# A change to a kernel

A Trainium2 kernel in Tile for eight cores. Each change is traced through the code before it is run; then its result is given, and at the end why.

## The inputs

From the reference program:

~~~python
D_MODEL = 1024
BATCH = 1
SEQ = 512
DEPTH = 2
MEM_LEN = 256
HEAD_DIM = 64
DA_HEADS = 4
DA_V_DIM = 2 * HEAD_DIM
GQ_HEADS = 8
GQ_KV_HEADS = 2
GQ_REP = GQ_HEADS // GQ_KV_HEADS
MX_HEADS = 4
MX_HEAD_DIM = 128
BRANCH_W = 512
N_BRANCHES = 3
GRID_W = 64
ROPE_THETA = 10000.0
Q_BLOCK = 128
NORM_EPS = 1e-6
N_GROUPS = 4
EXPERTS_PER_GROUP = 8
N_EXPERTS = N_GROUPS * EXPERTS_PER_GROUP
TOP_K = 2
D_EXPERT = 512
MOE_BLOCK = 128
IN_WIDTHS = (DA_HEADS * 2 * HEAD_DIM,
             DA_HEADS * 2 * HEAD_DIM,
             DA_HEADS * DA_V_DIM,
             GQ_HEADS * HEAD_DIM,
             GQ_KV_HEADS * HEAD_DIM,
             GQ_KV_HEADS * HEAD_DIM,
             MX_HEADS * MX_HEAD_DIM,
             N_BRANCHES * D_MODEL)
D_IN = sum(IN_WIDTHS)
kernel_name = 'hybrid_diffattn_axialgqa_memxattn_hiermoe'
F32 = jnp.float32
_drawn_inputs = setup_float32
def setup_float32(seed: int = 0) -> dict:
    key = jax.random.key(0)
    ks = jax.random.split(key, 32)
    def nrm(k, shape, scale):
        return jax.random.normal(k, shape, F32) * scale
    def gain(k, shape):
        return 1.0 + 0.02 * jax.random.normal(k, shape, F32)
    D = D_MODEL
    return {
        'x': nrm(ks[0], (BATCH, SEQ, D), 1.0),
        'mem': nrm(ks[1], (BATCH, MEM_LEN, D), 1.0),
        'mem_norm_g': gain(ks[2], (D,)),
        'w_mem_kv': nrm(ks[3], (D, 2 * MX_HEADS * MX_HEAD_DIM), D ** -0.5),
        'norm1_g': gain(ks[4], (DEPTH, D)),
        'w_in': nrm(ks[5], (DEPTH, D, D_IN), D ** -0.5),
        'lam_q1': nrm(ks[6], (DEPTH, HEAD_DIM), 0.1),
        'lam_k1': nrm(ks[7], (DEPTH, HEAD_DIM), 0.1),
        'lam_q2': nrm(ks[8], (DEPTH, HEAD_DIM), 0.1),
        'lam_k2': nrm(ks[9], (DEPTH, HEAD_DIM), 0.1),
        'subln_g': gain(ks[10], (DEPTH, DA_V_DIM)),
        'q_norm_g': gain(ks[11], (DEPTH, HEAD_DIM)),
        'k_norm_g': gain(ks[12], (DEPTH, HEAD_DIM)),
        'w_up_a': nrm(ks[13], (DEPTH, BRANCH_W, D), BRANCH_W ** -0.5),
        'w_up_b': nrm(ks[14], (DEPTH, BRANCH_W, D), BRANCH_W ** -0.5),
        'w_up_c': nrm(ks[15], (DEPTH, BRANCH_W, D), BRANCH_W ** -0.5),
        'w_out': nrm(ks[16], (DEPTH, D, D), D ** -0.5),
        'norm2_g': gain(ks[17], (DEPTH, D)),
        'w_router_group': nrm(ks[18], (DEPTH, D, N_GROUPS), D ** -0.5),
        'b_router_group': nrm(ks[19], (DEPTH, N_GROUPS), 0.01),
        'w_router_expert': nrm(ks[20], (DEPTH, D, N_EXPERTS), D ** -0.5),
        'b_router_expert': nrm(ks[21], (DEPTH, N_EXPERTS), 0.01),
        'w_exp_gate': nrm(ks[22], (DEPTH, N_EXPERTS, D, D_EXPERT), D ** -0.5),
        'w_exp_up': nrm(ks[23], (DEPTH, N_EXPERTS, D, D_EXPERT), D ** -0.5),
        'w_exp_down': nrm(ks[24], (DEPTH, N_EXPERTS, D_EXPERT, D), D_EXPERT ** -0.5),
        'final_norm_g': gain(ks[25], (D,)),
    }
def setup_float32(seed=0):
    import zlib
    import numpy as np
    out = dict(_drawn_inputs(seed))
    spreads = {}
    factors = {'mem_norm_g': 4.774,
     'q_norm_g': 5.048,
     'k_norm_g': 5.954,
     'b_router_group': 4.12,
     'b_router_expert': 3.202,
     'final_norm_g': 7.845,
     'lam_q2': 4.334,
     'subln_g': 2.837}
    for name, (base, spread) in spreads.items():
        noise = np.random.default_rng([zlib.crc32(name.encode()), seed]).standard_normal(out[name].shape)
        drawn = base * np.exp(spread * noise) if base else spread * noise
        out[name] = __import__('jax').numpy.asarray(drawn.astype(out[name].dtype))
    for name, factor in factors.items():
        out[name] = (out[name] * factor).astype(out[name].dtype)
    return out
def setup_inputs():
    return {k: jnp.asarray(v).astype(jnp.bfloat16) for k, v in setup_float32(0).items()}
~~~

## The kernel

This version passes the check below. Parts that the changes do not touch are left out, as marked.

~~~python
import math
import numpy as np
import concourse.bass as bass
import concourse.tile as tile
from concourse import mybir
F16 = mybir.dt.float16
BF = mybir.dt.bfloat16
F32 = mybir.dt.float32
I32 = mybir.dt.int32
AF = mybir.ActivationFunctionType
ALU = mybir.AluOpType
AX = mybir.AxisListType
# ... lines 13 to 15 left out
ALL = (ET.Pool, ET.Activation, ET.PE, ET.DVE, ET.SP)
# ... lines 17 to 28 left out
def kernel(tc, ins, outs):
    nc = tc.nc
    PE, V, A, G, SP = nc.tensor, nc.vector, nc.scalar, nc.gpsimd, nc.sync
    DEP = mybir.DependencyInfo(mybir.DependencyClass.Sync, mybir.DependencyReason.DATA)
    def after(a, b):
        tc.add_manual_dep(a.ins, b.ins.name, DEP, reason="gate")
    sp_pid = SP.snap(SP.partition_id())
    sp_pair = SP.snap(SP.partition_id() // 2)
    sp_gqa = SP.snap(SP.partition_id() // 4)
    c = SP.partition_id()
    fold = 64 * (c // 6) - 128 * (c // 5 + c // 6 + c // 7)
    sp_q = SP.snap(128 * c + 1024 * (c // 4))
    sp_ka = SP.snap(512 + 128 * (c % 4) + 1536 * (c // 4) + fold)
    sp_kb = SP.snap(576 + 128 * (c % 4) + 1472 * (c // 4) + fold)
    sp_va = SP.snap(1024 + 128 * (c % 4) + 1152 * (c // 4) + fold)
    sp_vb = SP.snap(1088 + 128 * (c % 4) + 1088 * (c // 4) + fold)
# ... lines 45 to 69 left out
    with (
# ... lines 71 to 74 left out
        tc.psum_pool(name="psq", bufs=1) as psq,
        tc.manual_schedule(engines=set(ALL)),
    ):
        def ps32(name="ps", shape=(128, 512)):
            return psp.tile(list(shape), F32, name=name, tag="ps")
        def ps16(name="pt", shape=(128, 1024)):
            return psp.tile(list(shape), F16, name=name, tag="ps")
# ... lines 82 to 84 left out
        def load(out, in_, gate=None, deep=3):
            m = SP.dma_start(out=out, in_=in_)
# ... lines 87 to 90 left out
            recent.append(m)
            return m
        xb = S([64, 1024], BF, "xb", "mp")
        SP.dma_start(out=xb[:], in_=ins["x"][0])
        c_all = cp.tile([128, 768], F16, name="c_all")
        SP.dma_start(out=c_all[:], in_=d_cst[:, :])
        idn = c_all[:, 0:128]
        upp = c_all[:, 128:256]
# ... lines 99 to 104 left out
        A.activation(out=junk[:], in_=mhalf[:], func=AF.Square)
        graw = [cp.tile([n, 128], BF, name=f"graw{i}") for i, n in enumerate((24, 18))]
        A.dma_start(out=graw[0][0:16, :], in_=ins["norm1_g"][:, :].rearrange("l (k p) -> (l k) p", p=128))
        A.dma_start(out=graw[0][16:24, :], in_=ins["mem_norm_g"][:].rearrange("(k p) -> k p", p=128))
        w4 = wp.tile([128, 8, 512], BF, name="w4")
        wg = wp.tile([128, 8, 384], BF, name="wg")
# ... lines 111 to 115 left out
        def w_in(l):
            return ins["w_in"][l].rearrange("(k p) c -> p k c", p=128)
        def load_qkv(l, half=None, gate=None, deep=3):
            for kh in (range(2) if half is None else (half,)):
                for lo, n, off in ((0, 128, sp_q), (128, 64, sp_ka), (192, 64, sp_kb), (256, 64, sp_va), (320, 64, sp_vb)):
                    load(w4[:, 4 * kh:4 * kh + 4, lo:lo + n], w_in(l)[:, 4 * kh:4 * kh + 4, bass.ds(off, n)], gate, deep)
        def load_cq(l, gate=None, deep=3):
            load(w4[:, :, 384:512], w_in(l)[:, :, bass.ds(sp_pair * 128 + 2304, 128)], gate, deep)
        def load_gates(l, gate=None):
            v = ins["w_in"][l].rearrange("(k p) c -> p k c", p=128)
            for b in (2, 0, 1):
                load(wg[:, :, 128 * b:128 * b + 128], v[:, :, bass.ds(sp_pid * 128 + 2816 + 1024 * b, 128)], gate)
        def load_mid(l, gate=None):
            for b, nm in enumerate(("w_up_a", "w_up_b", "w_up_c")):
                load(wup[:, 4 * b:4 * b + 4, :], ins[nm][l].rearrange("(f p) c -> p f c", p=128)[:, :, bass.ds(sp_pid * 128, 128)], gate)
            load(wo[:], ins["w_out"][l, bass.ds(sp_pid * 128, 128), :], gate)
        def expert_loads(l):
            for nms in (("w_exp_gate", "w_exp_up"), ("w_exp_down",)):
                for j in range(4):
                    for nm in nms:
                        dst = dict(w_exp_gate=xg_, w_exp_up=xu_, w_exp_down=xd_)[nm]
                        vw = ins[nm][l, bass.ds(sp_pid + 8 * j, 1)].rearrange("o (k p) c -> p (o k) c", p=128)
# ... lines 138 to 140 left out
        queues = [expert_loads(l) for l in range(2)]
        def load_exp(l, n, gate=None):
            for _ in range(n):
                nxt = next(queues[l], None)
                if nxt:
                    load(nxt[0], nxt[1], gate, 5)
        memb = xd_[:, 3, 0:2, :]
        wmk = xd_[:, 3, 2:4, :].rearrange("p a (b c) -> p (a b) c", c=256)
        tyt = cp.tile([128, 16], F32, name="tyt")
        tR = cp.tile([128, 2, 4, 64], F16, name="tR")
        gqk = cp.tile([128, 2, 2, 64], BF, name="gqk")
        SP.dma_start(out=gqk[:, :, 0], in_=ins["q_norm_g"][:, :].partition_broadcast(128))
        SP.dma_start(out=gqk[:, :, 1], in_=ins["k_norm_g"][:, :].partition_broadcast(128))
        load(memb, ins["mem"][0].rearrange("(t p) d -> p t d", p=128), None, 99)
        load_qkv(0, 0, None, 99)
        lamv = S([128, 4, 2, 64], BF, "lamv", "y16b")
        wr_raw = S([128, 2, 8, 36], BF, "wr_raw", "gy")
        brow = cp.tile([64, 2, 36], BF, name="brow")
        sml = cp.tile([128, 24], F32, name="sml")
        g2r = cp.tile([64, 1024], BF, name="g2r")
        def rest_loads(gate):
            after(SP.dma_start(out=tyt[:], in_=d_ty[bass.ds(sp_gqa, 1)].rearrange("o p c -> p (o c)")), gate)
            SP.dma_start(out=tR[:], in_=d_rope[bass.ds(sp_gqa, 1)].rearrange("o p s t e -> p (o s) t e"))
            load_cq(0, None, 99)
            SP.dma_start(out=graw[1][0:16, :], in_=ins["norm2_g"][:, :].rearrange("l (k p) -> (l k) p", p=128))
            SP.dma_start(out=graw[1][16:18, :], in_=ins["subln_g"][:, :])
            for i, nm in enumerate(("lam_q1", "lam_k1", "lam_q2", "lam_k2")):
                SP.dma_start(out=lamv[:, i], in_=ins[nm][:, :].partition_broadcast(128))
            wmv_ = ins["w_mem_kv"][:, :].rearrange("(k p) c -> p k c", p=128)
            load(wmk[:, :, 0:128], wmv_[:, :, bass.ds(sp_pair * 128, 128)])
            load(wmk[:, :, 128:256], wmv_[:, :, bass.ds(sp_pair * 128 + 512, 128)])
            load_gates(0)
            load_mid(0)
            SP.dma_start(out=g2r[:], in_=ins["norm2_g"][0].partition_broadcast(64))
            for l in range(2):
                SP.dma_start(out=wr_raw[:, l, :, 0:4], in_=ins["w_router_group"][l].rearrange("(k p) c -> p k c", p=128))
                SP.dma_start(out=wr_raw[:, l, :, 4:36], in_=ins["w_router_expert"][l].rearrange("(k p) c -> p k c", p=128))
            SP.dma_start(out=brow[:, :, 0:4], in_=ins["b_router_group"][:, :].partition_broadcast(64))
            SP.dma_start(out=brow[:, :, 4:36], in_=ins["b_router_expert"][:, :].partition_broadcast(64))
            SP.dma_start(out=sml[:], in_=d_small[:, :])
            load_exp(0, 7)
        x16f = cp.tile([128, 1024], F16, name="x16")
        V.memset(x16f[64:128, :], 0.0)
        x16 = x16f[0:64, :]
        gcol = cp.tile([128, 42], F32, name="gcol")
        def gains(i):
            n = (24, 18)[i]
            ps = ps32("psg")
            PE.matmul(ps[:, 0:n], lhsT=graw[i][:], rhs=idn[0:n, 0:n], start=True, stop=True)
            V.tensor_copy(out=gcol[:, 24 * i:24 * i + n], in_=ps[:, 0:n])
        def warm(n):
            ps = ps32("psw")
            for _ in range(n):
                PE.matmul(ps[:], lhsT=idn, rhs=c_all[:, 0:512], start=True, stop=True)
        def rstd_of(ss, n, cols, scale, nm):
            ms = S([n, cols], F32, "ms" + nm)
            V.tensor_scalar(out=ms[:], in0=ss, scalar1=scale, scalar2=EPS, op0=ALU.mult, op1=ALU.add)
            r = S([n, cols], F32, "rs" + nm)
            G.tensor_tensor(out=r[:], in0=ms[:], in1=mhalf[0:n, 0:cols], op=ALU.pow)
            return r
        def x_squares(srcs, before=None, psum=True):
            ss = S([64, 2], F32, "ss")
            sq = [S([64, 512], F16, f"sq{h}", ("sqh", "ptm_")[h]) for h in range(2)]
            A.activation(out=sq[0][:], in_=srcs[0], func=AF.Square, accum_out=ss[:, 0:1])
            if before:
                before()
            q = srcs[1]
            if psum:
                A.activation(out=sq[1][:], in_=q, func=AF.Square, accum_out=ss[:, 1:2])
            else:
                V.scalar_tensor_tensor(out=sq[1][:], in0=q, scalar=1.0, in1=q, op0=ALU.mult, op1=ALU.mult, accum_out=ss[:, 1:2])
            return ss
# ... lines 213 to 233 left out
        def prep_rope(l):
            if l == 0:
                V.tensor_scalar(out=gqk[:], in0=gqk[:], scalar1=tyt[:, 0:1], scalar2=tyt[:, 1:2], op0=ALU.mult, op1=ALU.add)
            t = tB
            for b in range(4):
                gv = gqk[:, l, b // 2]
                V.tensor_tensor(out=t[:, 0, :, b], in0=tR[:, 0], in1=gv.unsqueeze(1).to_broadcast([128, 4, 64]), op=ALU.mult)
                for h in range(2):
                    V.tensor_tensor(out=t[:, 1, :, b, 32 * h:32 * h + 32], in0=tR[:, 1, :, 32 * h:32 * h + 32],
                                    in1=gv[:, 32 - 32 * h:64 - 32 * h].unsqueeze(1).to_broadcast([128, 4, 32]), op=ALU.mult)
        def prep_lam():
            lp = S([128, 2, 2, 64], F32, "lp", "dgm")
            for i in range(2):
                V.tensor_tensor(out=lp[:, i], in0=lamv[:, 2 * i], in1=lamv[:, 2 * i + 1], op=ALU.mult)
            ls = cp.tile([128, 2, 2], F32, name="ls")
            V.reduce_sum(out=ls[:], in_=lp[:], axis=AX.X)
            A.activation(out=ls[:], in_=ls[:], func=AF.Exp)
            for l in range(2):
                yield
                li = 0.8 - 0.6 * math.exp(-0.3 * l)
                t = cp.tile([128, 1], F32, name=f"nlam{l}")
                V.tensor_tensor(out=t[:], in0=ls[:, 1, l:l + 1], in1=ls[:, 0, l:l + 1], op=ALU.subtract)
                V.tensor_scalar(out=t[:], in0=t[:], scalar1=-li, scalar2=None, op0=ALU.add)
                m = cp.tile([128, 4], F32, name=f"mco{l}")
                V.scalar_tensor_tensor(out=m[:], in0=tyt[:, 10:14], scalar=t[:], in1=tyt[:, 6:10], op0=ALU.mult, op1=ALU.add)
                mco[l] = m
                g_ = cp.tile([128, 1], F32, name=f"gsub{l}")
                V.tensor_scalar(out=g_[:], in0=gcol[:, 40 + l:41 + l], scalar1=1.0 - li, scalar2=tyt[:, 1:2], op0=ALU.mult, op1=ALU.mult)
                V.tensor_tensor(out=g_[:], in0=g_[:], in1=tyt[:, 0:1], op=ALU.add)
                gsub[l] = g_
            yield
        bias = cp.tile([64, 2, 36], F32, name="bias")
        def prep_router():
            for l in range(2):
                w_ = cp.tile([128, 8, 36], F16, name=f"wr{l}")
                V.tensor_copy(out=w_[:, :, 0:4], in_=wr_raw[:, l, :, 0:4])
                V.tensor_copy(out=w_[:, :, 4:36].rearrange("p k (c j) -> p k c j", j=4),
                              in_=wr_raw[:, l, :, 4:36].rearrange("p k (j c) -> p k c j", c=8))
                wr[l] = w_
            V.tensor_copy(out=bias[:, :, 0:4], in_=brow[:, :, 0:4])
            for l in range(2):
                V.tensor_copy(out=bias[:, l, 4:36].rearrange("p (c j) -> p c j", j=4),
                              in_=brow[:, l, 4:36].rearrange("p (j c) -> p c j", j=4))
# ... lines 277 to 291 left out
        mark = {}
        loops = []
        def h_send(l, get_r):
            dg = S([64, 64], F16, "dg")
            hT = [S([128, 8, 64, 4], F16, f"hT{h}", f"hx{h}") for h in range(2)]
            with tc.collective(replica_groups=RG, shared_outs=[hT[0][:], hT[1][:]], sems=2) as cc:
                r = x_rstd(get_r(), copy=l > 0)
                V.tensor_scalar(out=dg[:], in0=idn[0:64, 0:64], scalar1=r[:], scalar2=None, op0=ALU.mult)
                for h in range(2):
                    ps = ps32("psh", (128, 4, 64))
# ... lines 302 to 306 left out
                    cc.remote_dma_broadcast_einops(hT[h][:], msg[:], remote_sem=cc.sems[h], repeat="R p t k -> S p R t k")
# ... lines 308 to 311 left out
                else:
                    warm(7)
                    for _ in range(2):
                        mark["mT"] = next(mem_steps)
                for h in range(2):
                    cc.wait_inc(cc.sems[h], 16, acquire=[hT[h][:]])
            return [t[:].rearrange("p r (u t) k -> p t (r u) k", t=4) for t in hT]
        def mem_norm():
# ... lines 320 to 328 left out
                V.tensor_scalar(out=dm[:, t], in0=idn, scalar1=r[:, t:t + 1], scalar2=None, op0=ALU.mult)
            mT = S([128, 8, 256], F16, "mT", "y16a")
            for k2 in range(4):
                ps = ps32("psm", (128, 2, 256))
                for kk in range(2):
                    k = 2 * k2 + kk
                    for t in range(2):
                        m = PE.matmul(ps[:, kk, 128 * t:128 * t + 128], lhsT=memb[:, t, 128 * k:128 * k + 128],
                                  rhs=dm[:, t], start=True, stop=True)
                        mark.setdefault("memn", m)
                if k2 % 2:
                    V.tensor_tensor(out=mT[:, 2 * k2:2 * k2 + 2], in0=ps[:],
                                    in1=gcol[:, 16 + 2 * k2:18 + 2 * k2].unsqueeze(2).to_broadcast([128, 2, 256]), op=ALU.mult)
                else:
                    for kk in range(2):
                        A.activation(out=mT[:, 2 * k2 + kk], in_=ps[:, kk], func=AF.Copy, scale=gcol[:, 16 + 2 * k2 + kk:17 + 2 * k2 + kk])
            yield mT
        def mem_kv(mT, pc, qTm):
            ps = ps32("psk")
            for k in range(8):
                PE.matmul(ps[:, 0:256], lhsT=wmk[:, k, 0:128], rhs=mT[:, k], start=(k == 0), stop=(k == 7))
            ps_k = ps
            ps = ps32("psv")
            for t in range(2):
                for k in range(8):
                    PE.matmul(ps[:, 128 * t:128 * t + 128], lhsT=mT[:, k, 128 * t:128 * t + 128], rhs=wmk[:, k, 128:256],
                              start=(k == 0), stop=(k == 7))
            yield
            A.copy(out=qTm[:], in_=pc[:, 0:256])
            A.copy(out=mkT[:], in_=ps_k[:, 0:256])
# ... lines 359 to 364 stand in the diff
            with tc.collective(replica_groups=RG, shared_outs=[t[:] for t in oT + rp], sems=5) as cc:
                pss = attend(l, hT, oT, rp, cc)
            return lambda: sum_finish(pss, rp, ((0, 1), (2, 3)))
        def attend(l, hT, oT, rp, cc):
            raw = S([128, 4, 4, 64], F16, "raw", "sel")
            t1 = S([128, 4, 4, 64], F16, "t1")
            t2 = S([128, 4, 4, 64], F16, "t2")
            ssr = S([128, 4, 3], F32, "ssr")
            rr = S([128, 4, 3], F32, "rr")
            dkq = S([128, 12, 128], F16, "dkq", "selw")
            dk = dkq[:, 0:4]
            dq = dkq[:, 4:12].rearrange("p (i j) q -> p i j q", i=2)
            qTm = S([128, 256], F16, "qTm")
            pc = None
            pj = [ps32(f"pj{j}") for j in range(4)]
            def proj_c(kh):
                for k in range(4):
                    PE.matmul(pc[:, 0:256], lhsT=w4[:, 4 * kh + k, 384:512], rhs=hT[kh][:, bass.ds(pe_hf * 2, 2), :, k],
                              start=(kh == 0 and k == 0), stop=(kh == 1 and k == 3))
            if l == 0:
                mT = mark["mT"]
                rest_loads(mark["memn"])
                prep_rope(0)
            for kh in range(2):
                if kh == l:
                    pc = ps32("pc")
                if kh == 1 and l == 1:
                    proj_c(0)
                    proj_c(1)
                    A.copy(out=qTm[:], in_=pc[:, 0:256])
                for j in range(4):
                    for k in range(4):
                        m = PE.matmul(pj[j][:, 0:384], lhsT=hT[kh][:, j, :, k], rhs=w4[:, 4 * kh + k, 0:384],
                                      start=(kh == 0 and k == 0), stop=(kh == 1 and k == 3))
                        if j == 0 and k == 0:
                            mark["proj", l, kh] = m
# ... lines 401 to 405 left out
            def q_diag(j):
                A.activation(out=dq[:, 0, j], in_=idn, func=AF.Copy, scale=rr[:, j, 0:1])
# ... lines 408 to 411 left out
                                in0=raw[:, j].rearrange("p b (h e) -> p b h e", h=2)[:, :, ::-1, :],
                                in1=tB[:, 1, j].rearrange("p b (h e) -> p b h e", h=2), op=ALU.mult)
            if l == 0:
                proj_c(0)
                proj_c(1)
                kv_steps = mem_kv(mT, pc, qTm)
                next(kv_steps)
            def square(j):
                A.activation(out=sqr[:, j % 2, :, 0:64], in_=raw[:, j, 0:3], func=AF.Square, scale=0.125)
            def sumsq(j):
                square(j)
                V.reduce_sum(out=ssr[:, j], in_=sqr[:, j % 2], axis=AX.X)
            for j in range(4):
                A.copy(out=raw[:, j], in_=pj[j][:, 0:256].rearrange("p (b e) -> p b e", b=4))
                if j:
                    sumsq(j - 1)
                if j == 3:
                    sumsq(3)
                ropes(j)
                if j == 2:
                    pows(slice(0, 2), slice(0, 3))
            pows(slice(2, 4), slice(2, 3))
            pows(slice(2, 4), slice(0, 2))
            for j in range(2):
                A.copy(out=v_sb[:, j, 0:128], in_=pj[j][:, 256:384])
                k_diag(j)
            for j in range(2):
                q_diag(j)
            for j in range(2, 4):
# ... lines 441 to 460 stand in the diff
                for _ in range(n):
                    next(gate_steps, None)
            om = S([128, 3, 256], F16, "om")
            def mem_scores():
                ps = ps32("pss")
                for q in range(2):
                    PE.matmul(ps[:, 256 * q:256 * q + 256], lhsT=qTm[:, 128 * q:128 * q + 128], rhs=mkT[:], start=True, stop=True)
                return ps
            def mem_max(ps):
                nm = S([128, 2], F32, "nmm")
                V.tensor_reduce(out=nm[:], in_=ps[:].rearrange("p (q m) -> p q m", q=2), axis=AX.X, op=ALU.max, negate=True)
                V.tensor_scalar(out=nm[:], in0=nm[:], scalar1=128.0 ** -0.5, scalar2=None, op0=ALU.mult)
                return nm
            pm_ = S([128, 2, 256], F16, "pm_", "ptm_")
            sm_ = S([128, 2], F32, "smm")
            def mem_exp(ps, nm):
                for q in range(2):
                    A.activation(out=pm_[:, q], in_=ps[:, 256 * q:256 * q + 256], func=AF.Exp, bias=nm[:, q:q + 1],
                                 scale=128.0 ** -0.5, accum_out=sm_[:, q:q + 1])
            def mem_scale():
                V.reciprocal(out=sm_[:], in_=sm_[:])
                G.tensor_tensor(out=pm_[:], in0=pm_[:], in1=sm_[:].unsqueeze(2).to_broadcast([128, 2, 256]), op=ALU.mult)
            pmT = S([128, 2, 256], F16, "pmT", "sqh")
            def mem_tr():
                px = ps16("pxm")
                for kt in range(2):
                    for q in range(2):
                        PE.transpose(px[:, 256 * kt + 128 * q:256 * kt + 128 * q + 128], pm_[:, q, 128 * kt:128 * kt + 128], idn)
                V.tensor_copy(out=pmT[:].rearrange("p a b -> p (a b)"), in_=px[:, 0:512])
            def mem_out():
                ps = ps32("pso")
# ... lines 492 to 496 left out
            def tr_q(pr):
                px = ps32("ptq")
# ... lines 499 to 508 left out
            def tr_k(pr):
                px = ps32("ptk")
# ... lines 511 to 519 left out
            def score(hf, i):
                for j in (2 * hf, 2 * hf + 1):
                    ps = ps32("pss")
# ... lines 523 to 527 left out
            def first_diags():
                for j in range(2):
                    A.activation(out=dq[:, 0, j], in_=idn, func=AF.Copy, scale=nm[:, j, 0:1])
            def probs(hf, i):
                for kp in range(2):
                    ps = ps32("pst", (128, 2, 256))
# ... lines 534 to 542 left out
            def pv(hf, i):
                for jj in range(2):
                    j = 2 * hf + jj
                    if i == 0:
                        O[j] = ps32("pO")
# ... lines 548 to 550 left out
            def fin(hf):
# ... lines 552 to 574 left out
            def fin3(hf):
                for j in (2 * hf, 2 * hf + 1):
                    if hf:
                        V.tensor_scalar(out=ot[:, j], in0=oa[:, j], scalar1=rsa[:, j:j + 1], scalar2=None, op0=ALU.mult)
                    else:
                        A.activation(out=ot[:, j], in_=oa[:, j], func=AF.Copy, scale=rsa[:, j:j + 1])
            def finish(pr):
                px = ps16("pto")
                for q in range(2):
                    mark["fin", l] = PE.transpose(px[:, 128 * q:128 * q + 128], ot[:, 2 * pr + q], idn)
# ... lines 585 to 589 left out
            def up(pr, gy):
                ps = ps32("psu")
                for b in range(2):
                    for f in range(4):
                        m = PE.matmul(ps[:, 256 * b:256 * b + 256], lhsT=wup[:, 4 * b + f], rhs=oT[pr][:, 4 * b + f, :], start=(f == 0), stop=(f == 3))
                mark["up", l, pr] = m
                V.scalar_tensor_tensor(out=gy[:], in0=tg[:, 0:2, 256 * pr:256 * pr + 256], scalar=1.0,
                                       in1=ps[:].rearrange("p (b q) -> p b q", b=2), op0=ALU.add, op1=ALU.mult)
                V.tensor_tensor(out=gy[:, 0], in0=gy[:, 0], in1=gy[:, 1], op=ALU.add)
                V.tensor_tensor(out=mn[:, 256 * pr:256 * pr + 256], in0=gy[:, 0], in1=mp[:, 256 * pr:256 * pr + 256], op=ALU.add)
            def wout(pr):
                for t in range(2):
                    for h in range(2):
                        ps = ps32("psw_")
                        m = PE.matmul(ps[:], lhsT=mn[:, 256 * pr + 128 * t:256 * pr + 128 * t + 128], rhs=wo[:, 512 * h:512 * h + 512],
                                      start=True, stop=True)
                        o = ys[pr][:, t, 512 * h:512 * h + 512]
                        if h == 0:
                            V.tensor_scalar(out=o, in0=ps[:], scalar1=0.5, scalar2=None, op0=ALU.mult)
                        else:
                            A.mul(out=o, in_=ps[:], mul=0.5)
                mark["wout", l, pr] = m
                cc.remote_dma_broadcast_einops(rp[pr][:], ys[pr][:], remote_sem=cc.sems[3 + pr], rearrange="R (S u) t d -> S (R u) t d")
            if l:
                load_mid(1, mark["proj", 1, 0])
                load_exp(1, 22)
            if l:
                ps_m = mem_scores()
                fill(7)
            tr_k(0)
            tr_q(0)
            tr_k(1)
            q_diag(2)
# ... lines 623 to 628 stand in the diff
            score(0, 0)
            tr_q(1)
            first_diags()
            score(0, 1)
            for j in range(2, 4):
                A.copy(out=v_sb[:, j, 0:128], in_=pj[j][:, 256:384])
            if l == 0:
                fill(4)
            score(1, 0)
            mem_exp(ps_m, nm_m)
            probs(0, 0)
            score(1, 1)
            probs(0, 1)
            pv(0, 0)
            probs(1, 0)
            mem_scale()
            pv(0, 1)
            if l == 0:
                next(lam_steps)
            mem_tr()
            probs(1, 1)
            fin(0)
            fin2(0)
            pv(1, 0)
# ... lines 653 to 671 stand in the diff
                PE.matmul(ps[:], lhsT=wup[:, 8 + f], rhs=oT[2][:, 2 * f:2 * f + 2, :], start=(f == 0), stop=(f == 3))
            V.scalar_tensor_tensor(out=mp[:], in0=tg[:, 2], scalar=1.0, in1=ps[:], op0=ALU.add, op1=ALU.mult)
            gy = [S([128, 2, 256], F16, "gy"), S([128, 2, 256], F16, "gy1", "t2")]
            for pr in range(2):
                cc.wait_inc(cc.sems[pr], 16, acquire=[oT[pr][:]])
# ... lines 677 to 682 stand in the diff
                cc.wait_inc(cc.sems[3 + pr], 16, acquire=[rp[pr][:]])
            return out
        at = lambda v, ts: v[ts[0] // 2][:, ts[0] % 2:ts[-1] % 2 + 1]
        def sum_start():
            pss = [ps32("psx") for h in range(2)]
            for h in range(2):
                PE.matmul(pss[h][0:64, :], lhsT=idn[:, 0:64], rhs=x16f[:, 512 * h:512 * h + 512], start=True, stop=False)
            return pss
        def sum_finish(pss, rp, pieces):
            for i, ts in enumerate(pieces):
                for h in range(2):
                    for t in ts:
                        m = PE.matmul(pss[h][0:64, :], lhsT=sel_r[:, t], rhs=rp[t // 2][:, t % 2, 512 * h:512 * h + 512],
                                  start=False, stop=(t == 3))
                        if i == 0 and h == 0 and t == ts[0]:
                            mark["sum"] = m
            out = [p[0:64, :] for p in pss]
            return out
        def reduce_into_x(produce, y, pieces):
            rp = [S([128, 2, 1024], F16, f"rp{h}", f"hx{h}") for h in range(2)]
            with tc.collective(replica_groups=RG, shared_outs=[rp[0][:], rp[1][:]], sems=len(pieces)) as cc:
                for i, ts in enumerate(pieces):
                    produce(ts)
                    cc.remote_dma_broadcast_einops(at(rp, ts), at(y, ts), remote_sem=cc.sems[i], rearrange="R (S u) t d -> S (R u) t d")
                pss = sum_start()
                for i, ts in enumerate(pieces):
                    cc.wait_inc(cc.sems[i], 16, acquire=[at(rp, ts)])
            return lambda: sum_finish(pss, rp, pieces)
        def moe(l, get_r):
# ... lines 712 to 715 left out
            wm = S([64, 8, 4], F32, "wm")
            wc = S([128, 4, 4], F32, "wc")
            with tc.collective(replica_groups=RG, shared_outs=[xa[0][:], xa[1][:], wc[:]], sems=3) as cc:
                srcs = get_r()
                load_exp(l, 4, mark["sum"])
                xT = S([128, 8, 64], F16, "xT", "mn")
                def scaled(h):
                    V.tensor_tensor(out=xg[:, 512 * h:512 * h + 512], in0=srcs[h], in1=g2r[:, 512 * h:512 * h + 512], op=ALU.mult)
                    ps = ps32("psxt", (128, 4, 64))
# ... lines 725 to 731 left out
                SP.dma_start(out=g2r[:], in_=(ins["final_norm_g"][:] if l else ins["norm2_g"][1]).partition_broadcast(64))
                r = x_pow(ss)
                for h in range(2):
                    V.tensor_scalar(out=h16[:, 512 * h:512 * h + 512], in0=xg[:, 512 * h:512 * h + 512], scalar1=r[:], scalar2=None, op0=ALU.mult)
                    cc.remote_dma_broadcast_einops(xa[h][:], h16[:, 512 * h:512 * h + 512], remote_sem=cc.sems[h],
                                                   repeat="R (u t) d -> S (R u) t d", sizes=dict(t=4, u=16))
                ps = ps32("pslg")
                for k in range(8):
                    PE.matmul(ps[0:64, 0:36], lhsT=xT[:, k], rhs=wr[l][:, k], start=(k == 0), stop=(k == 7))
                lg = S([64, 36], F32, "lg")
                V.scalar_tensor_tensor(out=lg[:], in0=ps[0:64, 0:36], scalar=r[:], in1=bias[:, l], op0=ALU.mult, op1=ALU.add)
                ngm = S([64, 1], F32, "ngm")
                V.tensor_reduce(out=ngm[:], in_=lg[:, 0:4], axis=AX.X, op=ALU.max, negate=True)
                eg = S([64, 4], F32, "eg")
                sg = S([64, 1], F32, "sg")
                A.activation(out=eg[:], in_=lg[:, 0:4], func=AF.Exp, bias=ngm[:], accum_out=sg[:])
                pen = S([64, 4], F32, "pen")
                V.tensor_scalar(out=pen[:], in0=lg[:, 0:4], scalar1=ngm[:], scalar2=0.0, op0=ALU.add, op1=ALU.is_lt)
                em = S([64, 8, 4], F32, "em")
                V.scalar_tensor_tensor(out=em[:], in0=pen[:].unsqueeze(1).to_broadcast([64, 8, 4]), scalar=-1e30,
                                       in1=lg[:, 4:36].rearrange("p (c j) -> p c j", j=4), op0=ALU.mult, op1=ALU.add)
                emf = em[:].rearrange("p c j -> p (c j)")
                nv1 = S([64, 1], F32, "nv1")
                V.tensor_reduce(out=nv1[:], in_=emf, axis=AX.X, op=ALU.max, negate=True)
                m8 = S([64, 8], F32, "m8")
                V.max(out=m8[:], in_=emf)
                ex = S([64, 32], F32, "ex")
                A.activation(out=ex[:], in_=emf, func=AF.Exp, bias=nv1[:])
                se = S([64, 1], F32, "se")
                wv = S([64, 32], F32, "wv")
# ... lines 762 to 768 stand in the diff
                    cc.wait_inc(cc.sems[h], 16, acquire=[xa[h][:]])
                cc.wait_inc(cc.sems[2], 16, acquire=[wc[:]])
            for h in range(2):
                A.copy(out=x16[:, 512 * h:512 * h + 512], in_=srcs[h])
            for h in range(2):
                for t in range(2):
                    G.memset(ys[h][:, t], 0.0)
            warm(12)
# ... lines 777 to 783 stand in the diff
                load_cq(1)
                load_gates(1)
            for t in range(3):
                PE.matmul(ps[:, t + 1:4], lhsT=ones, rhs=mk[:, t:t + 1].to_broadcast([128, 3 - t, 4]), start=False, stop=(t == 2))
            pos = S([128, 4, 4], F16, "pos")
            V.tensor_tensor(out=pos[:], in0=ps[:], in1=mk[:], op=ALU.mult)
            ps = ps32("psct")
            for t in range(4):
                PE.matmul(ps[:, 0:4], lhsT=ones, rhs=mk[:, t], start=(t == 0), stop=(t == 3))
            sel = S([128, 4, 3, 128], F16, "sel")
            selw = S([128, 4, 3, 128], F16, "selw")
            def onehot(out, p, w):
                shp = [128, 4, p.shape[2], w]
                return V.tensor_tensor(out=out, in0=iota[:, 0:w].unsqueeze(1).unsqueeze(1).to_broadcast(shp),
                                       in1=p.unsqueeze(3).to_broadcast(shp), op=ALU.is_equal)
            def onehots():
                for i in range(2):
                    onehot(sel[:, :, i].rearrange("p t (c s) -> p t c s", c=2), pos[:, :, 2 * i:2 * i + 2], 64)
            onehots()
            lt = S([128, 4, 4], F32, "lt")
            V.tensor_tensor(out=lt[:], in0=sml[:, 0:16].rearrange("p (a b) -> p a b", a=4),
                            in1=ps[:, 0:4].unsqueeze(2).to_broadcast([128, 4, 4]), op=ALU.is_lt)
            V.reduce_sum(out=cq_[:, 0, 2:6], in_=lt[:], axis=AX.X)
            V.tensor_tensor(out=cq_[:, 1, 2:6], in0=cq_[:, 0, 2:6], in1=cq_[:, 0, 1:5], op=ALU.add)
            cum = S([128, 4], F32, "cum")
            V.tensor_tensor(out=cum[:], in0=cq_[:, 1, 2:6], in1=cq_[:, 1, 0:4], op=ALU.add)
            nx = S([128, 1], I32, "nx")
            V.tensor_scalar(out=nx[:], in0=cum[:, 3:4], scalar1=-1.0, scalar2=0.0, op0=ALU.add, op1=ALU.max)
            ic = S([128, 1], F32, "ic")
            V.memset(ic[:], 1.0)
            xe = S([128, 8, 384], F16, "xe", "tg")
# ... lines 815 to 840 left out
            def gather(sl, xo, eng=None):
                for kk in range(2):
                    ps = ps32("psga", (128, 4, 128))
# ... lines 844 to 848 left out
            def gate_up(c):
                ps = ps32("psgu")
# ... lines 851 to 856 left out
                A.activation(out=th[:], in_=ps[:, 0:256], func=AF.Tanh, scale=0.5)
# ... lines 858 to 861 left out
            def item_gate_up(j, xi, hT5):
                pss = []
                for w in (xg_, xu_):
                    ps = ps32("psg5")
# ... lines 866 to 868 left out
                    pss.append(ps)
                th = S([128, 512], F32, "th5", "t2")
                A.activation(out=th[:], in_=pss[0][:], func=AF.Tanh, scale=0.5)
# ... lines 872 to 879 left out
            def item_down(j, hi, yo, h):
                ps = ps32("psd5")
# ... lines 882 to 890 left out
            def extras():
                n = nc.values_load(nx[0:1, 0:1], min_val=0, max_val=4)
                loop = tc.For_i(0, n, 1, iteration_sync="reg_based", keep_semaphores=True, semaphores=loops[0].semaphores if loops else None)
                loops.append(loop)
                with loop:
                    slb = S([128, 4, 128], F16, "slb", "ptm_")
                    swb = S([128, 4, 128], F16, "swb", "sqh")
                    xeb = S([128, 8, 128], F16, "xeb", "tg")
                    htb = S([128, 512], F16, "htb", "cmb5")
                    hib = S([128, 4, 128], BF, "hib", "kT")
                    ylb = S([128, 1024], BF, "ylb", "sel")
                    cob = S([128, 512], F16, "cob", "t2")
                    ji2 = S([128, 1], I32, "ji2")
                    item_dispatch(ic[:], slb[:], swb[:], ji2[:])
                    gather(slb[:], xeb[:])
                    j2 = PE.value_load(ji2[0:1, 0:1], min_val=0, max_val=3)
                    item_gate_up(j2, xeb[:], htb[:])
                    item_tr(htb[:], hib[:])
                    combine_tr(swb[:], cob[:])
                    for h in range(2):
                        item_down(j2, hib[:], ylb[:], h)
                        for t in range(4):
                            ps = ps32("psov")
                            PE.matmul(ps[:], lhsT=cob[:, 128 * t:128 * t + 128], rhs=ylb[:, 512 * h:512 * h + 512], start=True, stop=True)
                            o = ys[t // 2][:, t % 2, 512 * h:512 * h + 512]
                            V.tensor_tensor(out=o, in0=o, in1=ps[:], op=ALU.add)
                    V.tensor_scalar(out=ic[:], in0=ic[:], scalar1=1.0, scalar2=None, op0=ALU.add)
            ji = S([128, 1], I32, "ji")
            item_dispatch(mhz[:, 0:1], sel[:, :, 2], selw[:, :, 2], ji[:])
            gather(sel[:, :, 0], xe[:, :, 0:128], A)
            gather(sel[:, :, 1], xe[:, :, 128:256], A)
            mark["exp", l, 0] = gate_up(0)
            g2 = gather(sel[:, :, 2], xe[:, :, 256:384])
            mark["exp", l, 1] = gate_up(1)
            jr = PE.value_load(ji[0:1, 0:1], min_val=0, max_val=3)
            ht5 = S([128, 512], F16, "ht5", "cmb5")
            item_gate_up(jr, xe[:, :, 256:384], ht5[:])
            for p_ in range(2):
# ... lines 929 to 934 stand in the diff
            mark["exp", l, 3] = gate_up(3)
            cmb = S([128, 3, 512], F16, "cmb", "t1")
            for p_ in (2, 0, 1):
                combine_tr(selw[:, :, p_], cmb[:, p_])
            ysl = S([128, 3, 1024], BF, "ysl", "oT2")
            for h in range(2):
                item_down(jr, hi5[:], ysl[:, 2], h)
                for p_ in range(2):
                    ps = ps32("psdn")
                    for f in range(4):
                        for jj in range(2):
                            m = PE.matmul(ps[64 * jj:64 * jj + 64, :], lhsT=hid[:, 2 * p_ + jj, f],
                                          rhs=xd_[:, 2 * p_ + jj, f, 512 * h:512 * h + 512], start=(f == 0), stop=(f == 3))
                    (V.tensor_copy if p_ else A.copy)(out=ysl[:, p_, 512 * h:512 * h + 512], in_=ps[:])
                mark["down", l, h] = m
            extras()
            def produce(ts):
                for t in ts:
                    for h in range(2):
                        ps = ps32("pscb")
                        for p_ in (2, 0, 1):
                            PE.matmul(ps[:], lhsT=cmb[:, p_, 128 * t:128 * t + 128], rhs=ysl[:, p_, 512 * h:512 * h + 512],
                                      start=(p_ == 2), stop=(p_ == 1))
                        o = ys[t // 2][:, t % 2, 512 * h:512 * h + 512]
                        V.tensor_tensor(out=o, in0=o, in1=ps[:], op=ALU.add)
            return reduce_into_x(produce, ys, ((0, 1), (2,), (3,)))
        hT = h_send(0, lambda: [xb[:, 0:512], xb[:, 512:1024]])
        for l in range(2):
            r = attention(l, hT)
            r = moe(l, r)
            if l == 0:
                hT = h_send(1, r)
# ... lines 967 to 971 left out
        with tc.collective(replica_groups=RG, shared_outs=[oall[0][:], oall[1][:], rb[:]], sems=3) as cc:
# ... lines 973 to 975 left out
            def scaled(h):
                V.tensor_tensor(out=xf[:, 512 * h:512 * h + 512], in0=srcs[h], in1=g2r[:, 512 * h:512 * h + 512], op=ALU.mult)
# ... lines 978 to 986 left out
        for h in range(2):
            for t in (2, 0, 3, 1):
                if t > 1:
                    A.activation(out=ob[h][:, t], in_=oall[h][:, t], func=AF.Copy, scale=rb[:, t])
                else:
                    V.tensor_scalar(out=ob[h][:, t], in0=oall[h][:, t], scalar1=rb[:, t], scalar2=None, op0=ALU.mult)
            for t in (0, 2):
                SP.dma_start(out=ov[:, t:t + 2, 512 * h:512 * h + 512], in_=ob[h][:, t:t + 2])
        tc.clear_semaphores(loops[0].semaphores)
~~~

## The check

Each version is built for the chip and then run in the instruction-level simulator with its race detector on. The run must end, and the outputs must be finite and agree with the reference within bounds. A version can fail by a data race, a semaphore race, a deadlock, NaN or inf, wrong values, a read of memory that it has not written, or a refusal by the build. The simulator fills memory that was never written with NaN and refuses most reads of bytes that still belong to an earlier tile. Tile gives a tile its slot at its first write; tiles of one tag take their slots in the order in which the code first writes them, while other ready work may be reordered; a deadlock over slots is found when the kernel is built.

## Change 1, to the kernel above

~~~diff
--- before.py
+++ after.py
@@ -359,6 +359,7 @@
             V.tensor_copy(out=mv_sb[:], in_=ps[:, 0:256].rearrange("p (t e) -> p t e", t=2))
             yield
         mem_steps = mem_norm()
+        lam_steps = prep_lam()
         def attention(l, hT):
             oT = [S([128, 8, 256], F16, f"oT{b}", ("xa0", "xa1", "oT2")[b]) for b in range(3)]
             rp = [S([128, 2, 1024], F16, f"rq{h}") for h in range(2)]
@@ -441,20 +442,23 @@
                 k_diag(j)
             if l == 0:
                 gains(1)
-                lam_steps = prep_lam()
                 next(lam_steps)
                 next(kv_steps)
             tg = S([128, 3, 512], F16, "tg")
-            gps = {}
+            tanhs = []
+            def flush():
+                while tanhs:
+                    b, ps = tanhs.pop(0)
+                    A.activation(out=tg[:, b], in_=ps[:], func=AF.Tanh, scale=0.5)
             def gates():
                 for b in (2, 0, 1):
-                    gps[0] = psq.tile([128, 512], F32, name="psgt", tag="gt")
+                    gp = ps32("psgt") if b == 0 else psq.tile([128, 512], F32, name="psgt", tag="gt")
                     for kh in range(2):
                         for k in range(4):
-                            PE.matmul(gps[0][:], lhsT=wg[:, 4 * kh + k, 128 * b:128 * b + 128], rhs=hT[kh][:, :, :, k],
+                            PE.matmul(gp[:], lhsT=wg[:, 4 * kh + k, 128 * b:128 * b + 128], rhs=hT[kh][:, :, :, k],
                                       start=(kh == 0 and k == 0), stop=(kh == 1 and k == 3))
                             if kh == 1 and k == 3:
-                                A.activation(out=tg[:, b], in_=gps[0][:], func=AF.Tanh, scale=0.5)
+                                tanhs.append((b, gp))
                             yield
             gate_steps = gates()
             def fill(n):
@@ -623,6 +627,7 @@
             q_diag(3)
             if l:
                 fill(1)
+                flush()
             else:
                 ps_m = mem_scores()
             nm_m = mem_max(ps_m)
@@ -653,19 +658,18 @@
             pv(1, 1)
             mem_out()
             fin(1)
-            fill(5 if l else 9)
             fin3(0)
+            fill(5 if l else 6)
             finish(0)
             fin2(1)
-            fill(4)
+            flush()
+            fill(6)
+            flush()
             fin3(1)
             finish(1)
-            load_exp(l, 4, mark["fin", l])
+            load_exp(l, 6, mark["fin", l])
             fill(24)
-            if l == 0:
-                next(lam_steps)
-                prep_rope(1)
-                prep_router()
+            flush()
             cc.wait_inc(cc.sems[2], 16, acquire=[oT[2][:]])
             ps = ps32("psu")
             for f in range(4):
@@ -677,6 +681,8 @@
                 up(pr, gy[pr])
             wout(0)
             wout(1)
+            if l == 0:
+                prep_router()
             out = sum_start()
             load_exp(l, 2, mark["up", l, 1])
             for pr in range(2):
@@ -762,7 +768,7 @@
                 V.scalar_tensor_tensor(out=wv[:], in0=emf, scalar=m8[:, 1:2], in1=ex[:], op0=ALU.is_ge, op1=ALU.mult, accum_out=se[:])
                 V.tensor_tensor(out=se[:], in0=se[:], in1=sg[:], op=ALU.mult)
                 V.reciprocal(out=se[:], in_=se[:])
-                V.tensor_scalar(out=wm[:].rearrange("p c j -> p (c j)"), in0=wv[:], scalar1=se[:], scalar2=None, op0=ALU.mult)
+                mark["rank"] = V.tensor_scalar(out=wm[:].rearrange("p c j -> p (c j)"), in0=wv[:], scalar1=se[:], scalar2=None, op0=ALU.mult)
                 cc.remote_dma_broadcast_einops(wc[:], wm[:], remote_sem=cc.sems[2], rearrange="R (u t) S j -> S (R u) t j",
                                                sizes=dict(t=4, u=16))
                 for h in range(2):
@@ -777,7 +783,7 @@
             mk = S([128, 4, 4], F16, "mk")
             V.tensor_scalar(out=mk[:], in0=wc[:], scalar1=0.0, scalar2=None, op0=ALU.is_gt)
             ps = ps32("psrk", (128, 4, 4))
-            mark["rank"] = PE.matmul(ps[:], lhsT=upp, rhs=mk[:], start=True, stop=False)
+            PE.matmul(ps[:], lhsT=upp, rhs=mk[:], start=True, stop=False)
             load_exp(l, 48, mark["rank"])
             if l == 0:
                 load_qkv(1)
@@ -929,6 +935,9 @@
                 V.tensor_tensor(out=selw[:, :, p_].rearrange("p t (c s) -> p t c s", c=2),
                                     in0=sel[:, :, p_].rearrange("p t (c s) -> p t c s", c=2),
                                     in1=wc[:, :, 2 * p_:2 * p_ + 2].unsqueeze(3).to_broadcast([128, 4, 2, 64]), op=ALU.mult)
+            if l == 0:
+                next(lam_steps)
+                prep_rope(1)
             mark["exp", l, 2] = gate_up(2)
             hi5 = S([128, 4, 128], BF, "hi5", "om")
             item_tr(ht5[:], hi5[:])
~~~

### Trace

1. The hunks, in order.
 - `lam_steps = prep_lam()` moves to kernel level; the assignment in `attend` goes.
 - `gps` becomes `gp`. Branch 0 takes a `ps32("psgt")` tile (tag "ps"), and branches 2 and 1 keep the "gt" bank. Tanh is queued in `tanhs` and issued by `flush()`.
 - `flush()` is added after `fill(1)` for l=1.
 - The fills are rearranged: `fill(9)/fill(5)` becomes 6 or 5 after `fin3(0)`, and `fill(4)` becomes 6, with three flushes. `load_exp` goes from 4 to 6. The third `next(lam_steps)`, `prep_rope(1)` and `prep_router()` leave this place.
 - `prep_router()` reappears after `wout(1)`; it touches `wr_raw` (tag "gy"), `brow`, `wr`, `bias`.
 - `mark["rank"]` moves from the PE matmul to the Vector write of `wm`.
 - `next(lam_steps)` and `prep_rope(1)` reappear in `moe` before `gate_up(2)`.

2. Generator scope. `attend` no longer assigns `lam_steps`, so the name resolves to the kernel-level variable in `attend` and in `moe`. The body of `prep_lam` starts only at the first `next`, which still follows `gains(1)`. The first `next` computes `ls` and stops at the yield of l=0. The second, after `pv(0, 1)`, makes `mco[0]` and `gsub[0]`. The third makes `mco[1]` and `gsub[1]`. That third one now sits in layer 0's `moe`, and layer 1's attention is traced later by `r = attention(l, hT)`. The values exist before use.

3. Gate counts for l=0. Each step is one matmul, and the eighth step of a branch appends to `tanhs` before yielding.
 - `fill(4)`: steps 1 to 4 of branch 2 in "gt".
 - `fill(6)`: total 10, so branch 2 is complete and branch 0 has 2 matmuls in a "ps" bank.
 - The first `flush()` issues the tanh of branch 2.
 - The next `fill(6)`: total 16, branch 0 complete. The second `flush()` issues its tanh.
 - `fill(24)`: branch 1 takes "gt", whose only reader, the tanh of branch 2, is already issued. The last `flush()` handles it.
 No matmul of branch 1 precedes the tanh that frees its bank.

4. Gate counts for l=1. `fill(7)` plus `fill(1)` makes 8, and `flush()` issues the tanh of branch 2. `fill(5)` gives branch 0 five matmuls, and the flush after `fin2(1)` finds nothing. `fill(6)` finishes branch 0 with 3 and starts branch 1 with 3, in a "gt" bank already read. `flush()` issues the tanh of branch 0; `fill(24)` gives the last 5 and the final flush ends it. Does each group keep its own bank? Branches 0 and 1 overlap only in different tiles, and two live tiles do not share a bank. The Trainium skill's PSUM page says a group's `first_mm` clears bits over its whole bank on the written quadrants, so separate banks are what is needed here.

5. Can the extra "ps" tile starve the ring? Between its first matmul and its tanh lie `finish(0)` (one "pto" tile) and the hidden body of `fin2(1)`. The buffer count of `psp` is not printed. However, `attend` already holds `pj[0..3]` and `pc` together and then takes "psk" and "psv" before `pj` is read, so at least seven slots are implied. The "pO" readers are in `fin`, which is partly left out. No shortage follows from the printed lines.

6. `tg` readers. `tg[:, 2]` is read for `mp` and `tg[:, 0:2]` in `up`, both after the final `flush()`, which empties the list. All three branches are written first.

7. `prep_rope(1)` in `moe`. It writes `tB` from `tR` and `gqk`, both `cp` tiles. Layer 0's ropes read `tB` earlier in code, and layer 1's read it later. `tB` had to survive the whole of `moe` under the old placement as well, since layer 1 read it afterwards, so its bytes are not lent to a `moe` tile. The write order closes it.

8. `mark["rank"]`. The gate is now a Vector instruction, used by `load_exp(l, 48, mark["rank"])` later in the same layer. It reads `se` and `wv` and does not depend on a later load, so SP waits on something that completes. The `load_exp(l, 6, …)` count only pulls loads earlier; destinations still carry tile dependencies on any readers that precede it.

9. `prep_router()` after `wout(1)`. Its source is `wr_raw = S([128, 2, 8, 36], BF, "wr_raw", "gy")`, filled by the loads in `rest_loads`. Who else has tag "gy"? `gy = [S([128, 2, 256], F16, "gy"), S([128, 2, 256], F16, "gy1", "t2")]`. By the form of the other calls, a name without a tag argument is its own tag, so `gy[0]` claims the slot of `wr_raw`.
 Old order: `prep_router()` read `wr_raw` before `up(0, gy[0])`. The last reads, `V.tensor_copy(out=w_[:, :, 0:4], in_=wr_raw[...])` and its partner for l=1, came ahead of the first write of `gy[0]`.
 New order on Vector: `up(0)` with `V.scalar_tensor_tensor(out=gy[:], …)`; then `up(1)`; `wout(0)`; `wout(1)`; then the four copies from `wr_raw`.

10. Does the tag have one slot or two? The definition of `S` is left out. The callers give evidence: `sq` of halves 0 and 1 uses tags "sqh" and "ptm_" at the same time, `hT` uses "hx0" and "hx1", and the second `gy` borrows "t2" so that two gy tiles can live together. With two slots per tag that second borrowing would have no purpose. One slot per tag fits all of them.

11. Following one slot. `wr_raw` holds "gy". Its release waits for all its accessors, which include the four Vector copies. The first write of `gy[0]` in `up(0)` needs that release. Could Vector run the copies first, as they are ready long before? `tc.manual_schedule(engines=set(ALL))` covers every engine, which points to code order on Vector, and `up(0)` comes first there. So the write of `gy[0]` waits for copies behind it in its own queue. `wout(0)` also needs `mn` from `up(0)`, so nothing downstream moves either. The cycle is closed on layer 0 and on every timing.

12. Would it instead overwrite `wr_raw` and show as stale or foreign bytes? The slot is given only when the earlier tile is released, and its readers were traced with it, so the claim blocks instead of overwriting. The build sees the slot cycle.

13. Weighing. The gate rework, the moved generator, the rope move and the new gate instruction all close. The moved `prep_router()` puts the reads of `wr_raw` behind the first write of the tile that takes its slot, a certain wait cycle at build. The remaining doubt is the unprinted slot count of `S`. The forecast is a deadlock over the "gy" slot.

Verdict before the run: it deadlocks (chance of passing: 8 in 100).

### Result

The version deadlocked.

~~~text
concourse.bass_interp.DeadlockException: Deadlock detected!
Tile gy_734 (needed by I-746, InstTensorScalarPtr from kernel.py::600) is waiting for a slot of tag 'gy' (without tag= or offset=, a tile's tag is its name) of pool 'sp' (bufs=1); all of that tag's slots are held by wr_raw_152.
If the tiles on a line above must be live at the same time, raise bufs= for their tag or give some of them another tag.
Core 0, ins I-747, InstTensorTensor from kernel.py::602 deadlocked waiting for instruction I-746, InstTensorScalarPtr from kernel.py::600 to complete in instruction I-747
Core 0, ins I-748, InstTensorTensor from kernel.py::603 deadlocked waiting for instruction I-746, InstTensorScalarPtr from kernel.py::600 to complete in instruction I-748
Core 0, ins I-748, InstTensorTensor from kernel.py::603 deadlocked waiting for instruction I-747, InstTensorTensor from kernel.py::602 to complete in instruction I-748
Core 0, ins I-759, InstTensorScalarPtr from kernel.py::600 deadlocked waiting for instruction I-748, InstTensorTensor from kernel.py::603 to start in instruction I-759
Core 0, ins I-760, InstTensorTensor from kernel.py::602 deadlocked waiting for instruction I-759, InstTensorScalarPtr from kernel.py::600 to complete in instruction I-760
Core 0, ins I-761, InstTensorTensor from kernel.py::603 deadlocked waiting for instruction I-759, InstTensorScalarPtr from kernel.py::600 to complete in instruction I-761
Core 0, ins I-761, InstTensorTensor from kernel.py::603 deadlocked waiting for instruction I-760, InstTensorTensor from kernel.py::602 to complete in instruction I-761
Core 0, ins I-763, InstMatmult from kernel.py::608 deadlocked waiting for instruction I-748, InstTensorTensor from kernel.py::603 to complete in instruction I-763
Core 0, ins I-764, InstTensorScalarPtr from kernel.py::612 deadlocked waiting for instruction I-763, InstMatmult from kernel.py::608 to complete in instruction I-764
Core 0, ins I-764, InstTensorScalarPtr from kernels/tile
~~~

## Trying a fix

Steps 9 to 11 found it: gy_734, first written by I-746 (line 600), waits for wr_raw_152 in the one slot of 'gy'; the message is cut. The repair must put `prep_router()` before `up(0)`. After `mp`, it needs no extra space and stays off that product.

~~~diff
--- before.py
+++ after.py
@@ -676,4 +676,6 @@
                 PE.matmul(ps[:], lhsT=wup[:, 8 + f], rhs=oT[2][:, 2 * f:2 * f + 2, :], start=(f == 0), stop=(f == 3))
             V.scalar_tensor_tensor(out=mp[:], in0=tg[:, 2], scalar=1.0, in1=ps[:], op0=ALU.add, op1=ALU.mult)
+            if l == 0:
+                prep_router()
             gy = [S([128, 2, 256], F16, "gy"), S([128, 2, 256], F16, "gy1", "t2")]
             for pr in range(2):
@@ -682,6 +684,4 @@
             wout(0)
             wout(1)
-            if l == 0:
-                prep_router()
             out = sum_start()
             load_exp(l, 2, mark["up", l, 1])
~~~

All copies from `wr_raw` now precede the first write of `gy[0]` in Vector order, so the slot is released before it is claimed. The loads behind those copies need nothing from `up`. No tile or byte is added. The remaining risk is a fault that the deadlock hid, such as a shortage of "ps" slots around the delayed tanh or an effect of the moved `prep_rope(1)`; the traced order makes both unlikely. Chance of passing: 90 in 100.

The patched version passed the check.

The run confirms that the slot cycle is gone and that the gate and rope changes pass with it; the patched version was not run on a chip. The patch cures the fault for the check. It gives up the place behind `wout(1)`: on Vector, `prep_router()` again precedes `up`. "must" is too strong: a tag of its own for `wr_raw`, at 1152 bytes per partition, could keep the late call if space allows.

## Why change 1 failed

The rule is that a tile's first write needs a free slot of its tag, and the earlier tile gives its slot up only after its last use. It comes from the message and from how Tile gives slots. Before the change, `prep_router()` ran after `fill(24)` and ahead of `up`, so the reads of `wr_raw` stood before the claim in Vector's order.

On a chip. The build stops while the instructions are being ordered, so no program exists and nothing reaches a chip.

The trace in hindsight. The forecast was right, and by the true cause. Steps 9 and 11 decided it, and both hold: the shared tag, then Vector's code order. In step 5, "at least seven slots are implied" does not follow: the first write of "psk" could wait until Activation's copies release `pj[0]`, and in the printed lines those copies need no later PE work.

Step 10 inferred one slot per tag from the callers because the definition of `S` is left out; the message's bufs=1 settles it. Step 11's reading of code order on Vector is supported by I-759 waiting for I-748 to start. Steps 5 and 7 rested on definitions or bodies left out. The patched version keeps the gate and rope changes, so they hold in the simulator, and no second fault showed.

To carry over. When a call that reads a staged tile moves later under a manual schedule, look up the tile's tag: with one slot, no use of it may wait for the first write of the next tile of that tag, whether by one engine's order, as here, or through other engines.
